# A change to a kernel

A Trainium2 kernel in Tile. Each change is traced through the code before it is run; then its result is given, and at the end why.

## The inputs

From the reference program:

~~~python
D_MODEL = 1024
BATCH = 1
SEQ = 1024
DEPTH = 1
DEC_BATCH = 1
DEC_SEQ = 64
PAST_LEN = 512
CHUNK = 64
N_HEADS_A = 16
N_KV_A = 4
HEAD_DIM_A = 64
GROUP_A = N_HEADS_A // N_KV_A
WINDOW = 128
WINDOW_CHUNKS = WINDOW // CHUNK
BAND = (WINDOW_CHUNKS + 1) * CHUNK
ROT_DIM = HEAD_DIM_A // 4
ROPE_THETA = 500000.0
WIDTH_A = N_HEADS_A * HEAD_DIM_A
KV_WIDTH_A = N_KV_A * HEAD_DIM_A
N_HEADS_B = 8
HEAD_DK_B = 128
HEAD_DV_B = 128
CONV_W = 4
QK_WIDTH_B = N_HEADS_B * HEAD_DK_B
WIDTH_B = N_HEADS_B * HEAD_DV_B
CONV_CH = 2 * QK_WIDTH_B + WIDTH_B
SPLITS = (WIDTH_A, KV_WIDTH_A, KV_WIDTH_A, WIDTH_A, CONV_CH, N_HEADS_B, N_HEADS_B, WIDTH_B, D_MODEL, D_MODEL)
D_IN = sum(SPLITS)
ALPHA = (2.0 * DEPTH) ** 0.25
BETA_INIT = (8.0 * DEPTH) ** -0.25
LN_EPS = 1e-5
RMS_EPS = 1e-6
L2_EPS = 1e-6
NEG_INF = -1e30
kernel_name = "hybrid_swa_sink_gated_deltanet_stream_step"
_first_inputs = setup_inputs
_narrow_inputs = setup_inputs
~~~

The reference program's inputs, by name, type and shape:

~~~text
x_prompt: float32 [1, 1024, 1024]
x_sample: float32 [1, 64, 1024]
cache_attn_k: float32 [1, 128, 4, 64]
cache_attn_v: float32 [1, 128, 4, 64]
state_conv: float32 [1, 3, 3072]
state_delta: float32 [1, 8, 128, 128]
w_in: float32 [1024, 8720]
attn_sinks: float32 [16]
conv_w: float32 [4, 3072]
a_log: float32 [8]
dt_bias: float32 [8]
delta_norm_w: float32 [128]
w_o_attn: float32 [1024, 1024]
w_o_delta: float32 [1024, 1024]
w_out: float32 [1024, 1024]
ln_g: float32 [1024]
ln_b: float32 [1024]
~~~

## The kernel

This version passes the check below. Parts that the changes do not touch are left out, as marked.

~~~python
import itertools
from contextlib import ExitStack, contextmanager
import numpy as np
import concourse.bacc as bacc
import concourse.bass as bass
import concourse.tile as tile
from concourse import mybir
from concourse.bass_utils import run_bass_kernel_spmd
F32 = mybir.dt.float32
F32R = mybir.dt.float32r
I32 = mybir.dt.int32
U8 = mybir.dt.uint8
AF = mybir.ActivationFunctionType
ALU = mybir.AluOpType
AX = mybir.AxisListType
PSUM = bass.MemoryType.PSUM
DRAM = bass.MemoryType.DRAM
D = 1024
SEQ = 1024
DEC = 64
NT = SEQ + DEC
KT = 8
PAST = 512
CH = 64
NCH = SEQ // CH + 1
NPAIR = 4
ALPHA = 2.0 ** 0.25
LN_EPS = 1e-5
RMS_EPS = 1e-6
L2_EPS = 1e-6
GROUPS = ((0, 384), (384, 384), (768, 320))
PBW = 6 * NT
EARLY, LATE = (0, 1, 2, 3, 4, 5, 6, 7), (2, 3, 4, 5, 6, 7, 0, 1)
KW = SEQ + 128 + DEC
NTILE_W = 2 + 8 + 8 + 8 + 8 + 32 + 16
SWAPMASK = [i + 8 if i < 8 else i - 8 if i < 16 else i for i in range(32)]
HS = (slice(0, 64), slice(64, 128))
SHORT = 2200
BLOCKS = 60000
NORM = 8000
STEP = (1800, 1600, 2200)
PROD = 4000
CGROUPS = ((0, 4), (4, 4), (8, 4), (12, 4), (16, 1))
class Build:
    def __init__(self, nc, tc, I, O):
        self.nc, self.tc, self.I, self.O = nc, tc, I, O
        self.n = 0
        self.order = EARLY
        self.hp = 0
        self.wn = 0
    def nm(self, s):
        self.n += 1
        return f"{s}_{self.n}"
    @contextmanager
    def urgent(self):
        tc = self.tc
        p = tc.cur_priority
        tc.cur_priority = self.hp
        yield
        self.hp = tc.cur_priority
        tc.cur_priority = p
    def t(self, pool, shape, tag, dt=F32, bufs=None):
        kw = {} if bufs is None else {"bufs": bufs}
        return pool.tile(shape, dt, tag=tag, name=self.nm(tag), **kw)
    def ps(self, shape=(128, 512)):
        return self.bgp.tile([128, 512], F32, tag="bg", name=self.nm("bg"), bufs=5)
    def pjt(self):
        return self.pjp.tile([128, 512], F32, tag="pj", name=self.nm("pj"), bufs=3)
    def split(self, hi, lo, raw):
        self.nc.scalar.activation(hi, raw, AF.Copy)
        self.nc.vector.tensor_tensor(lo, raw, hi.bitcast(F32), ALU.subtract)
    def rsqrt(self, out, a, tag, w):
        nc = self.nc
        ti = self.t(self.tiny, [128, w], tag + "i", I32)
        tf = self.t(self.tiny, [128, w], tag + "f")
        m = out.shape[0]
        ti, tf = ti[:m], tf[:m]
        nc.vector.tensor_scalar(ti, a.bitcast(I32), 1, None, ALU.logical_shift_right)
        nc.vector.tensor_scalar(out.bitcast(I32), ti, -1.0, float(0x5F3759DF), ALU.mult, ALU.add)
        for _ in range(3):
            nc.vector.tensor_tensor(tf, out, out, ALU.mult)
            nc.vector.scalar_tensor_tensor(tf, tf, -0.5, a, ALU.mult, ALU.mult)
            nc.vector.scalar_tensor_tensor(out, tf, 1.5, out, ALU.add, ALU.mult)
    def mm(self, o, l, r, start=True, stop=True):
        self.tc.keep_in_program_order(self.nc.tensor.matmul(o, l, r, start=start, stop=stop))
    def tr(self, o, x):
        self.tc.keep_in_program_order(self.nc.tensor.transpose(o, x, self.ident))
    def weave(self, chain, fill, scale=1.0):
        tc = self.tc
        need = 0
        base = tc.cur_priority
        lead, rest = base, base + 400_000
        for want in chain:
            lead = tc.cur_priority
            tc.cur_priority = rest
            need += want * scale
            while need > 0:
                n = next(fill, None)
# ... lines 99 to 106 left out
    def drain(work):
        for _ in work:
            pass
    def weights(self, parts=1):
        nc = self.nc
        with self.urgent():
            raw = self.t(self.wp, [128, KT, 128], "wraw", bufs=2)
            hi = self.t(self.wp, [128, KT, 128], "whi", F32R, bufs=2)
            lo = self.t(self.wp, [128, KT, 128], "wlo", F32R, bufs=2)
            for i in range(parts):
                k = slice(i * KT // parts, (i + 1) * KT // parts)
                nc.sync.dma_start(raw[:, k], self.I["w_tiles"][self.wn][:, k])
                self.split(hi[:, k], lo[:, k], raw[:, k])
            self.wn += 1
        return hi, lo
    def mm3(self, ps, hi, lo, kt, a, n, first, last):
        xk = self.ring[kt]
        self.mm(ps, hi[:, kt, :], xk[:, 0, a : a + n], first, False)
        yield n
        self.mm(ps, hi[:, kt, :], xk[:, 1, a : a + n], False, False)
        yield n
        self.mm(ps, lo[:, kt, :], xk[:, 0, a : a + n], False, last)
        yield n
    def project(self, evac, edge=False, w=None):
        hi, lo = w or self.weights()
        pss = [None] * 3
        if edge:
            for g, (a, n) in enumerate(GROUPS):
                pss[g] = self.pjt()
            for i, kt in enumerate(self.order):
                for g, (a, n) in enumerate(GROUPS):
                    yield from self.mm3(pss[g][:, :n], hi, lo, kt, a, n, i == 0, i == KT - 1)
            with self.urgent():
                for g, (a, n) in enumerate(GROUPS):
                    evac(g, a, n, pss[g][:, :n])
        else:
            for g, (a, n) in enumerate(GROUPS):
                ps = self.pjt()
                for kt in range(KT):
                    yield from self.mm3(ps[:, :n], hi, lo, kt, a, n, kt == 0, kt == KT - 1)
                evac(g, a, n, ps[:, :n])
    def load_x(self):
        nc = self.nc
        raw = self.t(self.pl, [128, KT, NT], "pl")
        self.ring = [self.t(self.rp, [128, 2, NT], "ring", F32R) for _ in range(KT)]
        self.w0 = []
        for g, (a, n) in enumerate(GROUPS):
            if g < 2:
                self.w0.append(self.weights(4 if g == 0 else 2))
            step = 1 if g == 0 else 2
            with self.urgent():
                for i, k in enumerate(range(0, KT, step)):
                    q = nc.scalar if i % 2 == 0 else nc.sync
                    q.dma_start(raw[:, k : k + step, a : a + n], self.I["xT"][k : k + step, :, a : a + n].rearrange("k p n -> p k n"))
                for kt in range(KT):
                    xk = self.ring[kt]
                    self.split(xk[:, 0, a : a + n], xk[:, 1, a : a + n], raw[:, kt, a : a + n])
    def fetch(self, src, raw, order=range(KT)):
        for kt in order:
            self.nc.sync.dma_start(raw[kt], src[kt])
    def refill(self, raw, src, order):
        self.order = order
        self.fetch(src, raw, [k for k in order if k < len(raw)])
        w = self.weights()
        raw = list(raw)
        while len(raw) < KT:
            raw.append(self.t(self.wp, [128, NT], "wraw", bufs=2))
            with self.urgent():
                self.fetch(src, raw, (len(raw) - 1,))
        self.reload(raw)
        return w
    def reload(self, raw):
        new = []
        for kt in self.order:
            with self.urgent():
                xk = self.t(self.rp, [128, 2, NT], "ring", F32R)
                self.split(xk[:, 0, :], xk[:, 1, :], raw[kt])
            new.append(xk)
        self.ring = [new[self.order.index(kt)] for kt in range(KT)]
    def consts(self):
        nc, I = self.nc, self.I
        cf = self.t(self.cp, [128, 2 * 128 + 2 * 64], "cf")
        nc.scalar.dma_start(cf, I["cf"])
        c = lambda i: cf[:, i * 128 : (i + 1) * 128]
        self.ident, self.stru2 = c(0), c(1)
        c = lambda i: cf[:, 256 + i * 64 : 256 + (i + 1) * 64]
        self.cmask, self.id64 = (c(i) for i in range(2))
# ... lines 194 to 197 left out
        sm = self.t(self.cp, [128, 24 * 4 + 24 * 3 + 4 + 4 + 1 + 8 + 12], "sm")
# ... lines 199 to 204 left out
        self.nsink = self.t(self.cp, [128, 4, 2], "nsink")
# ... lines 206 to 208 left out
        nc, I = self.nc, self.I
        wt = self.t(self.pl, [128, 2, KT, 272], "pl", F32R)
        hi, lo = wt[:, 0], wt[:, 1]
# ... lines 212 to 220 left out
        self.V = self.t(self.ap, [128, 9, 256], "V")
# ... lines 222 to 235 left out
    def gates(self, abt, cg):
# ... lines 237 to 248 left out
        W = [128, 4, NCH]
# ... lines 250 to 253 left out
        nc.scalar.activation(ex, aa, AF.Exp, scale=-1.0)
        nc.scalar.activation(aa, ex, AF.Ln, bias=1.0)
# ... lines 256 to 268 left out
        ps = self.ps()
# ... lines 270 to 278 left out
    def rope(self, ps, a, n, dst):
        nc = self.nc
        raw, sh = (self.t(self.rq, [128, 384], s, bufs=2) for s in ("rraw", "rsh"))
        nc.scalar.activation(raw[:, :n], ps, AF.Copy)
        nc.vector.stream_shuffle(sh[:, :n], raw[:, :n], SWAPMASK)
        nc.vector.tensor_tensor(sh[:, :n], sh[:, :n], self.sinT[:, a : a + n], ALU.mult)
        nc.vector.tensor_tensor(raw[:, :n], raw[:, :n], self.cosT[:, a : a + n], ALU.mult)
        for o, s, w in dst:
            r, t = raw[:, s : s + w], sh[:, s : s + w]
            if len(o.shape) == 3:
                r, t = (v.rearrange("p (c i) -> p c i", i=CH) for v in (r, t))
            nc.vector.tensor_tensor(o, r, t, ALU.add)
    def branch_a_keys(self):
        nc, I = self.nc, self.I
        self.kT = self.t(self.ap, [128, 2, KW], "kT")
        nc.scalar.dma_start(self.kT[:, :, SEQ : SEQ + 128], I["cache_k"])
        self.cv = self.t(self.ap, [128, 256], "cv")
        nc.scalar.dma_start(self.cv, I["cache_v"])
        self.rqp = rq = self.tc.tile_pool(name="rq", bufs=1)
# ... lines 298 to 301 left out
        for g, (a, n) in enumerate(GROUPS):
            for gp in range(2):
                ps = self.ps()[:, :n]
                for kt in range(KT):
                    self.drain(self.mm3(ps, *self.w0[gp], kt, a, n, kt == 0, kt == KT - 1))
                if g < 2:
                    dst = [(self.kT[:, gp, a : a + n], 0, n)]
                else:
                    w = SEQ - a
                    dst = [(self.kT[:, gp, a:SEQ], 0, w), (self.kT[:, gp, SEQ + 128 : KW], w, n - w)]
                self.rope(ps, a, n, dst)
    def branch_a_project(self, gates):
        nc = self.nc
        self.q = self.t(self.pl, [128, 4, NCH, 2, CH], "pl")
        for t in range(8):
            def ev(g, a, n, ps):
                self.rope(ps, a, n, [(self.q[:, t // 2, a // CH : (a + n) // CH, t % 2, :], 0, n)])
            work = self.project(ev)
            if t == 0:
                self.weave(gates, work)
# ... lines 322 to 324 left out
        for t in range(8):
            def ev(g, a, n, ps):
                th = self.t(self.mp, [128, 384], "gt", bufs=3)
                nc.scalar.activation(th[:, :n], ps, AF.Tanh, scale=0.5)
                nc.vector.scalar_tensor_tensor(self.sz[:, t, a : a + n], th[:, :n], 1.0, ps, ALU.add, ALU.mult)
            self.drain(self.project(ev))
        nc.sync.dma_start(self.O["o_nkp"], self.kT[:, :, SEQ - 128 : SEQ])
        nc.sync.dma_start(self.O["o_nks"], self.kT[:, :, KW - 128 : KW])
        nc.sync.dma_start(self.O["o_nvp"], self.V[:, 7, :])
        nc.sync.dma_start(self.O["o_nvs"][0:64], self.cv[64:128, :])
        nc.sync.dma_start(self.O["o_nvs"][64:128], self.V[0:64, 8, :])
    def gate_project(self, dst):
        nc = self.nc
        for t in range(8):
            def ev(g, a, n, ps):
                th = self.t(self.mp, [128, 384], "gt", bufs=3)
                nc.scalar.activation(th[:, :n], ps, AF.Tanh, scale=0.5)
                nc.sync.dma_start(dst[t, :, a : a + n], th[:, :n])
            yield from self.project(ev)
    def scores(self, cp, gp, hf):
        nc = self.nc
        g = 2 * gp + hf
        h0 = 64 * hf
        if cp == 8:
            spans = [(0, SEQ, 0, SEQ, 192)]
        elif cp == 0:
            spans = [(0, 0, 128, 0, 64), (1, 64, 64, 0, 128)]
        else:
            c = 2 * cp
            spans = [(0, c * 64, 0, (c - 2) * 64, 192), (1, c * 64 + 64, 0, (c - 1) * 64, 192)]
        nb = len(spans)
        mx, nm, es, sm = (self.t(self.at, [128, 2, 2], s, bufs=2) for s in ("mx", "nm", "es", "smm"))
        sc = []
        for u in range(2):
            ps = self.ps()
            for b, qc, off, k0, nk in spans:
                self.mm(
                    ps[:, b * 192 + off : b * 192 + off + nk],
                    self.q[h0 : h0 + 64, 2 * gp + u, qc // CH].rearrange("p i q -> p (i q)"),
                    self.kT[h0 : h0 + 64, gp, k0 : k0 + nk],
                )
            if cp == 0:
                for b, qc, off, k0, nk in spans:
                    nc.vector.tensor_reduce(mx[:, u, b : b + 1], ps[:, b * 192 + off : b * 192 + off + nk], AX.X, ALU.max)
            else:
                nc.vector.tensor_reduce(mx[:, u, :nb], ps[:, : 192 * nb].rearrange("p (b k) -> p b k", k=192), AX.X, ALU.max)
            sc.append(ps)
        ns = self.nsink[:, g, :, None].to_broadcast([128, 2, nb])
        nc.vector.scalar_tensor_tensor(nm[:, :, :nb], mx[:, :, :nb], -0.125, ns, ALU.mult, ALU.min)
        nc.vector.tensor_tensor(es[:, :, :nb], nm[:, :, :nb], ns, ALU.subtract)
        nc.scalar.activation(es[:, :, :nb], es[:, :, :nb], AF.Exp)
        P = self.t(self.at, [128, 2, 384], "P", bufs=2)
        for u in range(2):
            for b, qc, off, k0, nk in spans:
                lo, w = b * 192 + off, nk
                nc.scalar.activation(P[:, u, lo : lo + w], sc[u][:, lo : lo + w], AF.Exp, bias=nm[:, u, b : b + 1], scale=0.125, accum_out=sm[:, u, b : b + 1])
        nc.vector.tensor_tensor(sm[:, :, :nb], sm[:, :, :nb], es[:, :, :nb], ALU.add)
        nc.vector.reciprocal(sm[:, :, :nb], sm[:, :, :nb])
        for u in range(2):
            for b, qc, off, k0, nk in spans:
                lo, w = b * 192 + off, nk
                nc.vector.tensor_scalar(P[:, u, lo : lo + w], P[:, u, lo : lo + w], sm[:, u, b : b + 1], None, ALU.mult)
        return P
    def flip(self, cp, P):
        nc = self.nc
        PT = self.t(self.at, [128, 3, 2, 128], "PT", bufs=2)
        if cp == 0:
            parts = [(1, 128, 64), (2, 256, 128)]
        elif cp == 8:
            parts = [(0, 0, 128), (1, 128, 64)]
        else:
            parts = [(0, 0, 128), (1, 128, 128), (2, 256, 128)]
        for u in range(2):
            ps = self.pjt() if u else self.ps()
            for j, c0, w in parts:
                self.tr(ps[:w, j * 128 : (j + 1) * 128], P[:, u, c0 : c0 + w])
            ev = nc.vector.tensor_copy if u else nc.scalar.copy
            if 0 < cp < 8:
                ev(PT[:, :, u, :], ps[:, :384].rearrange("p (j m) -> p j m", m=128))
            else:
                for j, c0, w in parts:
                    ev(PT[:w, j, u, :], ps[:w, j * 128 : (j + 1) * 128])
        return PT
    def values(self, cp, gp, hf, PT, o):
        g = 2 * gp + hf
        vs = slice(g * 64, g * 64 + 64)
        r = lambda j, p: PT[p, j].rearrange("p u m -> p (u m)")
        full, lw, up = slice(0, 128), slice(0, 64), slice(64, 128)
        if cp == 8:
            terms = [[(self.cv[:, vs], r(0, full)), (self.V[lw, 8, vs], r(1, lw))]]
        elif cp == 0:
            terms = [[(self.V[lw, 0, vs], r(1, lw))], [(self.V[:, 0, vs], r(2, full))]]
        else:
            terms = [
                [(self.V[:, cp - 1, vs], r(0, full)), (self.V[lw, cp, vs], r(1, lw))],
                [(self.V[:, cp, vs], r(2, full)), (self.V[up, cp - 1, vs], r(1, up))],
            ]
        for b, tl in enumerate(terms):
            for i, (l, rr) in enumerate(tl):
                self.mm(o[b][HS[hf], :256], l, rr, i == 0, i == len(tl) - 1)
    def attention(self):
        nc = self.nc
        units = [(cp, gp, hf) for cp in range(9) for gp in range(2) for hf in range(2)]
        P, PT, o = {}, {}, None
        for i in range(len(units) + 2):
            if i > 1:
                cp, gp, hf = unit = units[i - 2]
                n = 1 if cp == 8 else 2
                if hf == 0:
                    o = [self.ps() for _ in range(n)]
                self.values(cp, gp, hf, PT.pop(unit), o)
                if hf == 1:
                    s = self.sz[:, 4 * gp : 4 * gp + 4, 128 * cp : 128 * cp + 64 * n].rearrange("p t (b q) -> p t b q", q=64)
                    for b in range(n):
                        nc.vector.tensor_tensor(s[:, :, b], o[b][:, :256].rearrange("p (t q) -> p t q", q=64), s[:, :, b], ALU.mult)
                    if gp == 1 and cp in (3, 7, 8):
                        lo, hi = {3: (0, 512), 7: (512, 1024), 8: (1024, NT)}[cp]
                        nc.sync.dma_start(self.prodA[:, :, lo:hi].rearrange("t p n -> p t n"), self.sz[:, :, lo:hi])
            if 0 < i <= len(units):
                unit = units[i - 1]
                PT[unit] = self.flip(unit[0], P.pop(unit))
            if i < len(units):
                P[units[i]] = self.scores(*units[i])
            yield 10100
    def pair_project(self, p, qkv):
        nc = self.nc
        for s in range(3):
            for h in range(2):
                ct = 8 * s + 2 * p + h
                prev = [None]
                def ev(g, a, n, ps, s=s, h=h, ct=ct, prev=prev):
                    pre = self.t(self.bp, [128, 390], "pre", bufs=2)
                    if g == 0:
                        nc.gpsimd.memset(pre[:, 0:3], 0.0)
                    else:
                        nc.gpsimd.tensor_copy(pre[:, 0:3], prev[0][:, 384:387])
                    if g < 2:
                        nc.scalar.activation(pre[:, 3 : 3 + n], ps, AF.Copy)
                        w = n
                    else:
                        nc.scalar.activation(pre[:, 3:259], ps[:, :256], AF.Copy)
                        nc.gpsimd.tensor_copy(pre[:, 259:262], self.sconv[:, ct, :])
                        nc.scalar.activation(pre[:, 262:326], ps[:, 256:320], AF.Copy)
                        w = 323
                        nc.gpsimd.tensor_copy(self.ncv[:, ct, 0, :], pre[:, 256:259])
                        nc.gpsimd.tensor_copy(self.ncv[:, ct, 1, :], pre[:, 323:326])
                    acc = self.t(self.bp, [128, 384], "acc", bufs=2)
                    th = self.t(self.mp, [128, 384], "gt", bufs=3)
                    cw = lambda j: self.convw[:, ct, j : j + 1]
                    nc.scalar.activation(acc[:, :w], pre[:, 0:w], AF.Copy, scale=cw(0))
                    for j in range(1, 4):
                        nc.vector.scalar_tensor_tensor(acc[:, :w], pre[:, j : j + w], cw(j), acc[:, :w], ALU.mult, ALU.add)
                    nc.scalar.activation(th[:, :w], acc[:, :w], AF.Tanh, scale=0.5)
                    for i, m in ((0, n),) if g < 2 else ((0, 256), (259, 64)):
                        c = (a + (i and 256)) // CH
                        o = qkv[:, s, c : c + m // CH, h, :]
                        v = lambda x: x[:, i : i + m].rearrange("p (c t) -> p c t", t=CH)
                        nc.vector.scalar_tensor_tensor(o, v(th), 1.0, v(acc), ALU.add, ALU.mult)
                    prev[0] = pre
                yield from self.project(ev)
                self.ready[p] += 1
    def zb_project(self, p):
        nc = self.nc
        for h in range(2):
            def ev(g, a, n, ps):
                th = self.t(self.mp, [128, 384], "gt", bufs=3)
                nc.scalar.activation(th[:, :n], ps, AF.Tanh, scale=0.5)
                nc.vector.scalar_tensor_tensor(th[:, :n], th[:, :n], 1.0, ps, ALU.add, ALU.mult)
                nc.sync.dma_start(self.zsd[2 * p + h, :, a : a + n], th[:, :n])
            yield from self.project(ev, edge=(p == NPAIR - 1 and h == 1))
    def decay(self, p, grp):
        nc = self.nc
        c0, n = grp
        S = [128, n, 64]
        gm = self.t(self.bp, [128, 4, 64], "w1k", bufs=3)
        nc.gpsimd.tensor_tensor(gm[:, :n], self.cmask[:, None, :].to_broadcast(S), self.g[:, p, c0 : c0 + n, None].to_broadcast(S), ALU.mult)
        ps = self.ps()
        self.mm(ps[:, : n * 64], self.stru2, gm[:, :n].rearrange("p c i -> p (c i)"))
        dt = self.t(self.bp, [128, 4, 64], "w1k", bufs=3)
        nc.scalar.activation(dt[:, :n].rearrange("p c i -> p (c i)"), ps[:, : n * 64], AF.Exp)
        nc.gpsimd.tensor_tensor(dt[:, :n], dt[:, :n], self.cmask[:, None, :].to_broadcast(S), ALU.mult)
        return dt
    def products(self, grp, qkv, d, dt):
        nc = self.nc
        c0, n = grp
        cs = slice(c0, c0 + n)
        S = [128, n, 64]
        ps = self.ps()
        for i in range(n):
            c = c0 + i
            for h in range(2):
                self.mm(ps[HS[h], i * 128 : i * 128 + 128], qkv[:, 1, c, h], qkv[:, 0:2, c, h])
        pv = ps[:, : n * 128].rearrange("p (c s i) -> p c s i", s=2, i=64)
        dg = self.t(self.bp, [128, 4, 64], "w1k", bufs=3)
        nc.vector.tensor_tensor(dg[:, :n], pv[:, :, 1, :], self.id64[:, None, :].to_broadcast(S), ALU.mult)
        nc.vector.tensor_reduce(d["ss"][:, cs], dg[:, :n], AX.X, ALU.add)
        nc.vector.tensor_tensor(d["P"][:, cs], pv[:, :, 0, :], dt[:, :n], ALU.mult)
        nc.vector.tensor_tensor(d["MT"][:, cs], pv[:, :, 1, :], dt[:, :n], ALU.mult)
    def blocks(self, p, d):
        nc = self.nc
        MT = d["MT"]
        W = [128, NCH]
        rk, F, nF, nk = (self.t(self.bp, W, s, bufs=2) for s in ("rk", "F", "nF", "nk"))
        ss = d["ss"]
        nc.vector.tensor_scalar(ss, ss, 4 * L2_EPS, None, ALU.add)
        self.rsqrt(rk, ss, "r17", NCH)
        nc.vector.scalar_tensor_tensor(nk, ss, 0.5, rk, ALU.mult, ALU.mult)
        nc.vector.tensor_tensor(F, rk, rk, ALU.mult)
        nc.vector.tensor_tensor(F, F, self.beta[:, p], ALU.mult)
        nc.vector.tensor_scalar(nF, F, -1.0, None, ALU.mult)
        d["F"], d["nk"] = F, nk
        nc.vector.tensor_tensor(MT, MT, nF[:, :, None].to_broadcast([128, NCH, 64]), ALU.mult)
        w2 = lambda: self.t(self.bp, [128, 512], "t2k", bufs=6)
        z = w2()
        nc.gpsimd.memset(z, 0.0)
        zi = z.rearrange("p (i c) -> p i c", c=32)[:, :, :NCH]
        for b in range(4):
            blk = MT[:, :, 16 * b : 16 * b + 16].rearrange("p c i -> p i c")
            if b == 0:
                nc.vector.tensor_scalar(zi, blk, self.m4[:, 0:1], None, ALU.mult)
            else:
                nc.vector.scalar_tensor_tensor(zi, blk, self.m4[:, b : b + 1], zi, ALU.mult, ALU.add)
        mu = w2()
        nc.vector.transpose(mu, z)
        mu = mu.rearrange("p (i b j) -> p i b j", b=2, j=16)
        tf = w2()
        nc.gpsimd.memset(tf, 0.0)
        T = tf.rearrange("p (b i j) -> p b i j", b=2, j=16)
        for b in range(2):
            nc.gpsimd.memset(tf[:, 256 * b : 256 * b + 256 : 17], 1.0)
        tmp = w2().rearrange("p (b i j) -> p b i j", b=2, j=16)
        for i in range(1, 16):
            t = tmp[:, :, :i, :i]
            nc.vector.tensor_tensor(t, T[:, :, :i, :i].rearrange("p b j c -> p b c j"),
                                    mu[:, i, :, None, :i].to_broadcast([128, 2, i, i]), ALU.mult)
            nc.vector.tensor_reduce(T[:, :, i, :i], t, AX.X, ALU.add)
        for nm, pat in (("XC", "p b i j -> p j b i"), ("UC", "p b i j -> p i b j")):
            a, o = w2(), self.t(self.bp, [128, 512], nm, bufs=1)
            nc.scalar.activation(a.rearrange("p (x b y) -> p x b y", b=2, y=16), T.rearrange(pat), AF.Copy)
            nc.vector.transpose(o, a)
            d[nm] = o.rearrange("p (j c) -> p c j", c=32)
    def prep(self, p, grp, qkv, d, e):
        nc = self.nc
        c0, n = grp
        cs = slice(c0, c0 + n)
        q2, k2, v2 = (qkv[:, s] for s in range(3))
        MT = d["MT"]
        X, V = (self.t(self.bp, [128, 4, 32], s) for s in ("X", "V"))
        Y = self.t(self.bp, [128, 4, 32], "Y", bufs=2)
        U, P = (self.t(self.bp, [128, 4, 128], s, bufs=2) for s in ("U", "PB"))
        Q = [slice(32 * k, 32 * k + 32) for k in range(4)]
        def spread(dst, src, m, w):
            S = [128, n, m.shape[1], w]
            nc.gpsimd.tensor_tensor(dst[:, :n].rearrange("p c (b j) -> p c b j", j=w), src[:, :, None, :].to_broadcast(S),
                                    m[:, None, :, None].to_broadcast(S), ALU.mult)
        def mul(l, r, quads=(0, 1, 2, 3), shift=0):
            ps = self.ps()
            for i in range(n):
                for q in quads:
                    self.mm(ps[Q[q + shift], i * 32 : i * 32 + 32], l(q, i), r[Q[q], i, :])
            return ps[:, : n * 32].rearrange("p (c i) -> p c i", i=32)
        def turn(t):
            ps = self.ps()
            for i in range(n):
                self.tr(ps[:, i * 128 : (i + 1) * 128], t[:, c0 + i].rearrange("p h t -> p (h t)"))
            return ps[:, : n * 128].rearrange("p (c d) -> p c d", d=128)
        B = [128, n, 128]
        spread(X, d["XC"][:, cs], self.m16, 16)
        spread(V, d["UC"][:, cs], self.m16, 16)
        ps = turn(k2)
        e["kd"] = self.t(self.bp, [128, 4, 128], "t2k", bufs=6)
        nc.vector.tensor_tensor(e["kd"][:, :n], ps, self.kd[:, p, cs, None].to_broadcast(B), ALU.mult)
        yield SHORT
        y = mul(lambda q, i: MT[Q[q], c0 + i, 32 * (q % 2) : 32 * (q % 2) + 32], X)
        nc.scalar.activation(Y[:, :n], y, AF.Copy)
        yield SHORT
        zu = mul(lambda q, i: Y[Q[q], i, :], V)
        z = mul(lambda q, i: V[Q[q], i, :], Y)
        nc.vector.copy_predicated(X[:, :n], self.masks[:, 0, None, :].to_broadcast([128, n, 32]), z)
        nc.vector.copy_predicated(V[:, :n], self.masks[:, 1, None, :].to_broadcast([128, n, 32]), zu)
        ps = turn(v2)
        e["vs"] = self.t(self.bp, [128, 4, 128], "t2k", bufs=6)
        nc.vector.tensor_tensor(e["vs"][:, :n], ps, d["nk"][:, cs, None].to_broadcast(B), ALU.mult)
        yield SHORT
        y = mul(lambda q, i: MT[Q[q], c0 + i, 32:64], X, (0, 2), 1)
        spread(U, V[:, :n], self.m32, 32)
        spread(P, d["P"][:, cs], self.m64, 64)
        e["P"] = P
        Y = self.t(self.bp, [128, 4, 32], "Y", bufs=2)
        for q in (1, 3):
            nc.scalar.activation(Y[Q[q], :n], y[Q[q]], AF.Copy)
        yield SHORT
        zu = mul(lambda q, i: Y[Q[q], i, :], V, (1, 3), -1)
        for q in (0, 2):
            nc.vector.tensor_copy(U[Q[q], :n, 32 * q + 32 : 32 * q + 64], zu[Q[q]])
        e["U"] = U
        ps = turn(q2)
        junk = self.t(self.bp, [128, 128], "junk", bufs=1)
        for i in range(n):
            nc.scalar.activation(junk, ps[:, i], AF.Square, accum_out=d["ssq"][:, c0 + i : c0 + i + 1])
        yield SHORT
    def step(self, p, c, i, e, qkv, S, d, out):
        nc = self.nc
        q2, k2 = qkv[:, 0], qkv[:, 1]
        if S is not None:
            ks = self.ps()
            for h in range(2):
                self.mm(ks[HS[h], 0:128], k2[:, c, h], S[:, h, :])
            for h in range(2):
                self.mm(ks[HS[h], 128:256], q2[:, c, h], S[:, h, :])
            R = self.t(self.bp, [128, 128], "R", bufs=2)
            nc.vector.scalar_tensor_tensor(R, ks[:, 0:128], self.negc[:, p, c : c + 1], e["vs"][:, i], ALU.mult, ALU.add)
            qs = self.t(self.bp, [128, 128], "qs", bufs=2)
            nc.scalar.activation(qs, ks[:, 128:256], AF.Copy, scale=self.egc[:, p, c : c + 1])
            yield STEP[0]
        else:
            R = e["vs"][:, i]
        vt = self.ps()
        self.mm(vt[:, 0:128], e["U"][:, i, :], R)
        vn = self.t(self.bp, [128, 128], "vn", bufs=2)
        nc.scalar.activation(vn, vt[:, 0:128], AF.Copy, scale=d["F"][:, c : c + 1])
        yield STEP[1]
        Sn = self.t(self.bp, [128, 2, 128], "S", bufs=2)
        for h in range(2):
            kv = self.ps()
            self.mm(kv[:, 0:128], e["kd"][HS[h], i, :], vn[HS[h], :])
            if S is None:
                nc.vector.tensor_copy(Sn[:, h], kv[:, 0:128])
            else:
                nc.vector.scalar_tensor_tensor(Sn[:, h], S[:, h], self.egl[h][:, p, c : c + 1], kv[:, 0:128], ALU.mult, ALU.add)
        pv = self.ps()
        self.mm(pv[:, 0:128], e["P"][:, i, :], vn)
        o = q2[:, c].rearrange("p h t -> p (h t)")
        pvv = pv[:, 0:128]
        if S is None:
            nc.vector.tensor_copy(o, pvv)
        else:
            nc.vector.tensor_tensor(o, qs, pvv, ALU.add)
        junk = self.t(self.bp, [128, 128], "junk", bufs=1)
        nc.scalar.activation(junk, o, AF.Square, accum_out=d["sso"][:, c : c + 1])
        out.append(Sn)
        yield STEP[2]
    def ahead(self, p, qkv, d):
        nc = self.nc
        for s in ("ss", "ssq", "sso"):
            d[s] = self.t(self.bp, [128, NCH], s, bufs=2)
        d["S0"] = self.t(self.bp, [128, 2, 128], "S0")
        nc.sync.dma_start(d["S0"], self.I["state_delta"][2 * p : 2 * p + 2].rearrange("h d e -> d h e"))
        for s in ("P", "MT"):
            d[s] = self.t(self.bp, [128, NCH, 64], s, bufs=1)
        dt = self.decay(p, CGROUPS[0])
        yield PROD
        for gi, grp in enumerate(CGROUPS):
            nxt = self.decay(p, CGROUPS[gi + 1]) if gi < 4 else None
            self.products(grp, qkv, d, dt)
            dt = nxt
            yield PROD
        self.blocks(p, d)
        yield BLOCKS
    def steps(self, p, qkv, d):
        nc = self.nc
        e = {}
        yield from self.prep(p, CGROUPS[0], qkv, d, e)
        out = [None]
        for gi, (c0, n) in enumerate(CGROUPS):
            nxt = {}
            side = self.prep(p, CGROUPS[gi + 1], qkv, d, nxt) if gi < 4 else iter(())
            for i in range(n):
                S = d["S0"] if gi == 4 else out[-1]
                for want in self.step(p, c0 + i, i, e, qkv, S, d, out):
                    next(side, None)
                    yield want
            self.drain(side)
            e = nxt
            if gi >= 3:
                nc.scalar.dma_start(self.O["o_nd"][gi - 3, 2 * p : 2 * p + 2].rearrange("h d e -> d h e"), out[-1])
    def norm(self, p, qkv, d):
        nc = self.nc
        ssq, sso = d["ssq"], d["sso"]
        rq, ro = (self.t(self.bp, [128, NCH], s, bufs=2) for s in ("rq", "ro"))
        nc.vector.tensor_scalar(ssq, ssq, 4 * L2_EPS, None, ALU.add)
        self.rsqrt(rq, ssq, "r17", NCH)
# ... lines 707 to 713 left out
        yield NORM
        for c0, n in CGROUPS:
            on, zs = (self.t(self.bp, [128, 4, 128], "t2k", bufs=6) for _ in range(2))
            zv = zs.rearrange("p c d -> p (c d)")[:, : n * 128].rearrange("p (h m) -> p h m", h=2)
            hc = (slice(2 * p, 2 * p + 2), slice(None), slice(c0 * 64, (c0 + n) * 64))
            nc.scalar.dma_start(zv, self.zsd[hc].rearrange("h p m -> p h m"))
            for i in range(n):
                c = c0 + i
                nc.scalar.activation(on[:, i], q2[:, c].rearrange("p h t -> p (h t)"), AF.Copy, scale=ro[:, c : c + 1])
            yield SHORT
            ps = self.ps()
# ... lines 725 to 734 left out
    def both(a, b):
        a = iter(a)
        for w in b:
            yield from itertools.islice(a, 2)
            yield w
        yield from a
    def out_a(self, w):
        nc = self.nc
        for t in range(8):
            def ev(g, a, n, ps):
                tg = self.t(self.mp, [128, 384], "gt", bufs=3)
                nc.sync.dma_start(tg[:, :n], self.gA[t, :, a : a + n])
                nc.vector.scalar_tensor_tensor(tg[:, :n], tg[:, :n], 1.0, ps, ALU.add, ALU.mult)
                nc.sync.dma_start(self.hA[t, :, a : a + n], tg[:, :n])
            yield from self.project(ev, edge=t in (0, 7), w=None if t else w)
    def out_b(self, w):
# ... lines 751 to 753 left out
        for t in range(8):
            def ev(g, a, n, ps):
                tg = self.t(self.mp, [128, 384], "gt", bufs=3)
                ha = self.t(self.fp, [128, 384], "ha", bufs=2)
                nc.sync.dma_start(ha[:, :n], self.hA[t, :, a : a + n])
                nc.sync.dma_start(tg[:, :n], self.gB[t, :, a : a + n])
                nc.vector.scalar_tensor_tensor(tg[:, :n], tg[:, :n], 1.0, ps, ALU.add, ALU.mult)
                nc.vector.tensor_tensor(self.h[:, t, a : a + n], ha[:, :n], tg[:, :n], ALU.add)
# ... lines 762 to 769 left out
        nc, I = self.nc, self.I
# ... lines 771 to 824 left out
    def run(self):
        tc = self.tc
        with ExitStack() as es:
            pool = lambda name, **kw: es.enter_context(tc.tile_pool(name=name, bufs=1, **kw))
            self.cp = pool("cp")
            self.tiny = pool("tiny")
            self.rp = es.enter_context(tc.tile_pool(name="rp", bufs=8))
# ... lines 832 to 835 left out
            self.prodA, self.prodB, self.gA, self.gB, self.zsd, self.hA = (
                dp.tile([8, 128, NT], F32, tag=s, name=s) for s in ("prodA", "prodB", "gA_d", "gB_d", "zs_d", "hA_d"))
            self.hp = tc.cur_priority
            tc.cur_priority = self.hp + 1_000_000
            with tc.tile_pool(name="mp", bufs=1) as self.mp:
                with tc.tile_pool(name="pla", bufs=2) as self.pl:
                    self.load_x()
                    self.consts()
                    with tc.tile_pool(name="ap", bufs=1) as self.ap:
# ... lines 845 to 847 left out
                        with tc.tile_pool(name="at", bufs=1) as self.at:
                            self.weave(self.attention(), gates)
                        self.drain(gates)
                with tc.tile_pool(name="plb", bufs=2) as self.plb:
                    with tc.tile_pool(name="bp", bufs=1) as self.bp:
# ... lines 853 to 867 left out
                with tc.tile_pool(name="plc", bufs=2) as self.pl:
                    with tc.tile_pool(name="fp", bufs=1) as self.fp:
                        self.drain(self.out_b(w))
                        self.final()
OUTS = {
# ... lines 873 to 880 left out
def q_channels():
    t = []
    for gp in range(2):
        for i in range(4):
            t.append(np.concatenate([np.arange(64) + 64 * (4 * (2 * gp + hf) + i) for hf in range(2)]))
    return t
# ... lines 887 to 900 left out
    same = (i[:, None] // 64) == (i[None, :] // 64)
# ... lines 902 to 909 left out
    cmask, id64 = f(j >= p), f(p == j)
# ... lines 911 to 916 left out
def kernel(x_prompt, x_sample, cache_attn_k, cache_attn_v, state_conv, state_delta, w_in, attn_sinks, conv_w,
# ... lines 918 to 922 left out
    qc = q_channels()
# ... lines 924 to 932 left out
    tiles = [lay(w[:, np.concatenate(cols)], len(cols))]
    tiles.append(lay(a(w_o_attn)[np.concatenate(qc)], 8))
    tiles.append(lay(a(w_o_delta), 8))
    ev, od = np.arange(0, 8, 2), np.arange(1, 8, 2)
# ... lines 937 to 963 left out
    I = {k: nc.dram_tensor(k, v.shape, mybir.dt.from_np(v.dtype), kind="ExternalInput").ap() for k, v in ins.items()}
    O = {k: nc.dram_tensor(k, s, F32, kind="ExternalOutput").ap() for k, s in OUTS.items()}
# ... lines 966 to 969 left out
    nk = lambda v: c(v.reshape(2, 64, 2, 128).transpose(3, 2, 0, 1)).reshape(1, 128, 4, 64)
# ... lines 971 to 975 left out
~~~

## The check

Each version is built for the chip and then run in the instruction-level simulator with its race detector on. The run must end, and the outputs must be finite and agree with the reference within bounds. A version can fail by a data race, a semaphore race, a deadlock, NaN or inf, wrong values, a read of memory that it has not written, or a refusal by the build. The simulator fills memory that was never written with NaN and refuses most reads of bytes that still belong to an earlier tile. Tile gives a tile its slot at its first write; tiles of one tag take their slots in the order in which the code first writes them, while other ready work may be reordered; a deadlock over slots is found when the kernel is built. The race detector takes semaphore waits and drains, with what follows from them, as order. Queue order serves between TensorE's matmuls and transposes, except in the row-tile case below; on another engine it does not order a compute instruction's write after an earlier compute instruction's read, whatever the distance. It also counts as data races, when nothing orders them, two engines on one PSUM bank and 32-partition quadrant, reads included; two matmuls from different row tiles of one tiling mode into one bank and quadrant; and two Pool instructions in which different Q7 cores both read or both write the same 16 partitions, the cores being counted from each operand's start partition. A wait on an engine's compute instruction covers its earlier compute instructions. Most reads of SBUF or PSUM bytes last written under another tensor's name are refused, padding included.

## Change 1, to the kernel above

~~~diff
--- before.py
+++ after.py
@@ -1,5 +1,5 @@
 import itertools
-from contextlib import ExitStack, contextmanager
+from contextlib import ExitStack, contextmanager, nullcontext
 import numpy as np
 import concourse.bacc as bacc
 import concourse.bass as bass
@@ -36,7 +36,7 @@
 SWAPMASK = [i + 8 if i < 8 else i - 8 if i < 16 else i for i in range(32)]
 HS = (slice(0, 64), slice(64, 128))
 SHORT = 2200
-BLOCKS = 60000
+BLOCKS = (65000, 65000, 65000, 70000)
 NORM = 8000
 STEP = (1800, 1600, 2200)
 PROD = 4000
@@ -127,12 +127,12 @@
         yield n
         self.mm(ps, lo[:, kt, :], xk[:, 0, a : a + n], False, last)
         yield n
-    def project(self, evac, edge=False, w=None):
+    def project(self, evac, edge=False, w=None, soon=False):
         hi, lo = w or self.weights()
         pss = [None] * 3
         if edge:
             for g, (a, n) in enumerate(GROUPS):
-                pss[g] = self.pjt()
+                pss[g] = self.ps() if w else self.pjt()
             for i, kt in enumerate(self.order):
                 for g, (a, n) in enumerate(GROUPS):
                     yield from self.mm3(pss[g][:, :n], hi, lo, kt, a, n, i == 0, i == KT - 1)
@@ -144,7 +144,8 @@
                 ps = self.pjt()
                 for kt in range(KT):
                     yield from self.mm3(ps[:, :n], hi, lo, kt, a, n, kt == 0, kt == KT - 1)
-                evac(g, a, n, ps[:, :n])
+                with self.urgent() if soon else nullcontext():
+                    evac(g, a, n, ps[:, :n])
     def load_x(self):
         nc = self.nc
         raw = self.t(self.pl, [128, KT, NT], "pl")
@@ -341,10 +342,8 @@
                 nc.scalar.activation(th[:, :n], ps, AF.Tanh, scale=0.5)
                 nc.sync.dma_start(dst[t, :, a : a + n], th[:, :n])
             yield from self.project(ev)
-    def scores(self, cp, gp, hf):
-        nc = self.nc
-        g = 2 * gp + hf
-        h0 = 64 * hf
+    def scores(self, cp, gp, u):
+        nc = self.nc
         if cp == 8:
             spans = [(0, SEQ, 0, SEQ, 192)]
         elif cp == 0:
@@ -354,36 +353,35 @@
             spans = [(0, c * 64, 0, (c - 2) * 64, 192), (1, c * 64 + 64, 0, (c - 1) * 64, 192)]
         nb = len(spans)
         mx, nm, es, sm = (self.t(self.at, [128, 2, 2], s, bufs=2) for s in ("mx", "nm", "es", "smm"))
-        sc = []
-        for u in range(2):
-            ps = self.ps()
-            for b, qc, off, k0, nk in spans:
+        sc = [self.ps() for _ in range(2)]
+        for b, qc, off, k0, nk in spans:
+            for hf in range(2):
                 self.mm(
-                    ps[:, b * 192 + off : b * 192 + off + nk],
-                    self.q[h0 : h0 + 64, 2 * gp + u, qc // CH].rearrange("p i q -> p (i q)"),
-                    self.kT[h0 : h0 + 64, gp, k0 : k0 + nk],
+                    sc[hf][:, b * 192 + off : b * 192 + off + nk],
+                    self.q[HS[hf], 2 * gp + u, qc // CH].rearrange("p i q -> p (i q)"),
+                    self.kT[HS[hf], gp, k0 : k0 + nk],
                 )
+        for hf, ps in enumerate(sc):
             if cp == 0:
                 for b, qc, off, k0, nk in spans:
-                    nc.vector.tensor_reduce(mx[:, u, b : b + 1], ps[:, b * 192 + off : b * 192 + off + nk], AX.X, ALU.max)
+                    nc.vector.tensor_reduce(mx[:, hf, b : b + 1], ps[:, b * 192 + off : b * 192 + off + nk], AX.X, ALU.max)
             else:
-                nc.vector.tensor_reduce(mx[:, u, :nb], ps[:, : 192 * nb].rearrange("p (b k) -> p b k", k=192), AX.X, ALU.max)
-            sc.append(ps)
-        ns = self.nsink[:, g, :, None].to_broadcast([128, 2, nb])
+                nc.vector.tensor_reduce(mx[:, hf, :nb], ps[:, : 192 * nb].rearrange("p (b k) -> p b k", k=192), AX.X, ALU.max)
+        ns = self.nsink[:, 2 * gp : 2 * gp + 2, u, None].to_broadcast([128, 2, nb])
         nc.vector.scalar_tensor_tensor(nm[:, :, :nb], mx[:, :, :nb], -0.125, ns, ALU.mult, ALU.min)
         nc.vector.tensor_tensor(es[:, :, :nb], nm[:, :, :nb], ns, ALU.subtract)
         nc.scalar.activation(es[:, :, :nb], es[:, :, :nb], AF.Exp)
         P = self.t(self.at, [128, 2, 384], "P", bufs=2)
-        for u in range(2):
+        for hf, ps in enumerate(sc):
             for b, qc, off, k0, nk in spans:
-                lo, w = b * 192 + off, nk
-                nc.scalar.activation(P[:, u, lo : lo + w], sc[u][:, lo : lo + w], AF.Exp, bias=nm[:, u, b : b + 1], scale=0.125, accum_out=sm[:, u, b : b + 1])
+                k = slice(b * 192 + off, b * 192 + off + nk)
+                nc.scalar.activation(P[:, hf, k], ps[:, k], AF.Exp, bias=nm[:, hf, b : b + 1], scale=0.125, accum_out=sm[:, hf, b : b + 1])
         nc.vector.tensor_tensor(sm[:, :, :nb], sm[:, :, :nb], es[:, :, :nb], ALU.add)
         nc.vector.reciprocal(sm[:, :, :nb], sm[:, :, :nb])
-        for u in range(2):
+        for hf in range(2):
             for b, qc, off, k0, nk in spans:
-                lo, w = b * 192 + off, nk
-                nc.vector.tensor_scalar(P[:, u, lo : lo + w], P[:, u, lo : lo + w], sm[:, u, b : b + 1], None, ALU.mult)
+                k = slice(b * 192 + off, b * 192 + off + nk)
+                nc.vector.tensor_scalar(P[:, hf, k], P[:, hf, k], sm[:, hf, b : b + 1], None, ALU.mult)
         return P
     def flip(self, cp, P):
         nc = self.nc
@@ -394,49 +392,48 @@
             parts = [(0, 0, 128), (1, 128, 64)]
         else:
             parts = [(0, 0, 128), (1, 128, 128), (2, 256, 128)]
-        for u in range(2):
-            ps = self.pjt() if u else self.ps()
+        for hf in range(2):
+            ps = self.pjt() if hf else self.ps()
             for j, c0, w in parts:
-                self.tr(ps[:w, j * 128 : (j + 1) * 128], P[:, u, c0 : c0 + w])
-            ev = nc.vector.tensor_copy if u else nc.scalar.copy
+                self.tr(ps[:w, j * 128 : (j + 1) * 128], P[:, hf, c0 : c0 + w])
+            ev = nc.vector.tensor_copy if hf else nc.scalar.copy
             if 0 < cp < 8:
-                ev(PT[:, :, u, :], ps[:, :384].rearrange("p (j m) -> p j m", m=128))
+                ev(PT[:, :, hf, :], ps[:, :384].rearrange("p (j m) -> p j m", m=128))
             else:
                 for j, c0, w in parts:
-                    ev(PT[:w, j, u, :], ps[:w, j * 128 : (j + 1) * 128])
+                    ev(PT[:w, j, hf, :], ps[:w, j * 128 : (j + 1) * 128])
         return PT
-    def values(self, cp, gp, hf, PT, o):
-        g = 2 * gp + hf
-        vs = slice(g * 64, g * 64 + 64)
-        r = lambda j, p: PT[p, j].rearrange("p u m -> p (u m)")
+    def values(self, cp, gp, u, PT, o):
         full, lw, up = slice(0, 128), slice(0, 64), slice(64, 128)
         if cp == 8:
-            terms = [[(self.cv[:, vs], r(0, full)), (self.V[lw, 8, vs], r(1, lw))]]
+            terms = [[(self.cv, full, 0), (self.V[:, 8], lw, 1)]]
         elif cp == 0:
-            terms = [[(self.V[lw, 0, vs], r(1, lw))], [(self.V[:, 0, vs], r(2, full))]]
+            terms = [[(self.V[:, 0], lw, 1)], [(self.V[:, 0], full, 2)]]
         else:
             terms = [
-                [(self.V[:, cp - 1, vs], r(0, full)), (self.V[lw, cp, vs], r(1, lw))],
-                [(self.V[:, cp, vs], r(2, full)), (self.V[up, cp - 1, vs], r(1, up))],
+                [(self.V[:, cp - 1], full, 0), (self.V[:, cp], lw, 1)],
+                [(self.V[:, cp], full, 2), (self.V[:, cp - 1], up, 1)],
             ]
         for b, tl in enumerate(terms):
-            for i, (l, rr) in enumerate(tl):
-                self.mm(o[b][HS[hf], :256], l, rr, i == 0, i == len(tl) - 1)
+            for i, (v, p, j) in enumerate(tl):
+                for hf in range(2):
+                    g = 2 * gp + hf
+                    self.mm(o[HS[hf], 256 * b + 128 * u : 256 * b + 128 * u + 128], v[p, g * 64 : g * 64 + 64], PT[p, j, hf], i == 0, i == len(tl) - 1)
     def attention(self):
         nc = self.nc
-        units = [(cp, gp, hf) for cp in range(9) for gp in range(2) for hf in range(2)]
+        units = [(cp, gp, u) for cp in range(9) for gp in range(2) for u in range(2)]
         P, PT, o = {}, {}, None
         for i in range(len(units) + 2):
             if i > 1:
-                cp, gp, hf = unit = units[i - 2]
+                cp, gp, u = unit = units[i - 2]
                 n = 1 if cp == 8 else 2
-                if hf == 0:
-                    o = [self.ps() for _ in range(n)]
-                self.values(cp, gp, hf, PT.pop(unit), o)
-                if hf == 1:
+                if u == 0:
+                    o = self.ps()
+                self.values(cp, gp, u, PT.pop(unit), o)
+                if u == 1:
                     s = self.sz[:, 4 * gp : 4 * gp + 4, 128 * cp : 128 * cp + 64 * n].rearrange("p t (b q) -> p t b q", q=64)
                     for b in range(n):
-                        nc.vector.tensor_tensor(s[:, :, b], o[b][:, :256].rearrange("p (t q) -> p t q", q=64), s[:, :, b], ALU.mult)
+                        nc.vector.tensor_tensor(s[:, :, b], o[:, 256 * b : 256 * b + 256].rearrange("p (t q) -> p t q", q=64), s[:, :, b], ALU.mult)
                     if gp == 1 and cp in (3, 7, 8):
                         lo, hi = {3: (0, 512), 7: (512, 1024), 8: (1024, NT)}[cp]
                         nc.sync.dma_start(self.prodA[:, :, lo:hi].rearrange("t p n -> p t n"), self.sz[:, :, lo:hi])
@@ -491,16 +488,21 @@
                 nc.scalar.activation(th[:, :n], ps, AF.Tanh, scale=0.5)
                 nc.vector.scalar_tensor_tensor(th[:, :n], th[:, :n], 1.0, ps, ALU.add, ALU.mult)
                 nc.sync.dma_start(self.zsd[2 * p + h, :, a : a + n], th[:, :n])
-            yield from self.project(ev, edge=(p == NPAIR - 1 and h == 1))
-    def decay(self, p, grp):
-        nc = self.nc
+            last = p == NPAIR - 1
+            yield from self.project(ev, edge=last and h == 1, soon=last)
+    def logs(self, p, grp):
         c0, n = grp
         S = [128, n, 64]
-        gm = self.t(self.bp, [128, 4, 64], "w1k", bufs=3)
-        nc.gpsimd.tensor_tensor(gm[:, :n], self.cmask[:, None, :].to_broadcast(S), self.g[:, p, c0 : c0 + n, None].to_broadcast(S), ALU.mult)
+        gm = self.t(self.bp, [128, 4, 64], "w1k", bufs=4)
+        self.nc.gpsimd.tensor_tensor(gm[:, :n], self.cmask[:, None, :].to_broadcast(S), self.g[:, p, c0 : c0 + n, None].to_broadcast(S), ALU.mult)
+        return gm
+    def decay(self, grp, gm):
+        nc = self.nc
+        n = grp[1]
+        S = [128, n, 64]
         ps = self.ps()
         self.mm(ps[:, : n * 64], self.stru2, gm[:, :n].rearrange("p c i -> p (c i)"))
-        dt = self.t(self.bp, [128, 4, 64], "w1k", bufs=3)
+        dt = self.t(self.bp, [128, 4, 64], "w1k", bufs=4)
         nc.scalar.activation(dt[:, :n].rearrange("p c i -> p (c i)"), ps[:, : n * 64], AF.Exp)
         nc.gpsimd.tensor_tensor(dt[:, :n], dt[:, :n], self.cmask[:, None, :].to_broadcast(S), ALU.mult)
         return dt
@@ -515,7 +517,7 @@
             for h in range(2):
                 self.mm(ps[HS[h], i * 128 : i * 128 + 128], qkv[:, 1, c, h], qkv[:, 0:2, c, h])
         pv = ps[:, : n * 128].rearrange("p (c s i) -> p c s i", s=2, i=64)
-        dg = self.t(self.bp, [128, 4, 64], "w1k", bufs=3)
+        dg = self.t(self.bp, [128, 4, 64], "w1k", bufs=4)
         nc.vector.tensor_tensor(dg[:, :n], pv[:, :, 1, :], self.id64[:, None, :].to_broadcast(S), ALU.mult)
         nc.vector.tensor_reduce(d["ss"][:, cs], dg[:, :n], AX.X, ALU.add)
         nc.vector.tensor_tensor(d["P"][:, cs], pv[:, :, 0, :], dt[:, :n], ALU.mult)
@@ -619,7 +621,7 @@
             nc.vector.tensor_copy(U[Q[q], :n, 32 * q + 32 : 32 * q + 64], zu[Q[q]])
         e["U"] = U
         ps = turn(q2)
-        junk = self.t(self.bp, [128, 128], "junk", bufs=1)
+        junk = self.t(self.bp, [128, 4, 64], "w1k", bufs=4).rearrange("p c i -> p (c i)")[:, :128]
         for i in range(n):
             nc.scalar.activation(junk, ps[:, i], AF.Square, accum_out=d["ssq"][:, c0 + i : c0 + i + 1])
         yield SHORT
@@ -660,7 +662,7 @@
             nc.vector.tensor_copy(o, pvv)
         else:
             nc.vector.tensor_tensor(o, qs, pvv, ALU.add)
-        junk = self.t(self.bp, [128, 128], "junk", bufs=1)
+        junk = self.t(self.bp, [128, 4, 64], "w1k", bufs=4).rearrange("p c i -> p (c i)")[:, :128]
         nc.scalar.activation(junk, o, AF.Square, accum_out=d["sso"][:, c : c + 1])
         out.append(Sn)
         yield STEP[2]
@@ -672,15 +674,20 @@
         nc.sync.dma_start(d["S0"], self.I["state_delta"][2 * p : 2 * p + 2].rearrange("h d e -> d h e"))
         for s in ("P", "MT"):
             d[s] = self.t(self.bp, [128, NCH, 64], s, bufs=1)
-        dt = self.decay(p, CGROUPS[0])
+        gm = self.logs(p, CGROUPS[0])
+        yield PROD
+        dt = self.decay(CGROUPS[0], gm)
+        gm = self.logs(p, CGROUPS[1])
         yield PROD
         for gi, grp in enumerate(CGROUPS):
-            nxt = self.decay(p, CGROUPS[gi + 1]) if gi < 4 else None
+            nxt = self.decay(CGROUPS[gi + 1], gm) if gi < 4 else None
             self.products(grp, qkv, d, dt)
             dt = nxt
+            if gi < 3:
+                gm = self.logs(p, CGROUPS[gi + 2])
             yield PROD
         self.blocks(p, d)
-        yield BLOCKS
+        yield BLOCKS[p]
     def steps(self, p, qkv, d):
         nc = self.nc
         e = {}
~~~

### Trace

1. Hunks in order.
- `nullcontext` import; `BLOCKS` becomes a tuple.
- `project`: new `soon`; edge tiles come from tag "bg" (5 slots) when `w` is given; `evac` may run under `urgent`.
- `scores`: the unit is (cp, gp, u), the inner index `hf`; two "bg" tiles; new `nsink` slice.
- `flip`: `u` renamed `hf`.
- `values`, `attention`: `o` is one "bg" tile in place of `n`; the groups are 128 columns wide.
- `zb_project`: passes `soon=last`.
- `decay` split into `logs` and `decay`; tag "w1k" goes from 3 to 4 slots; both `junk` tiles move to "w1k".
- `ahead`: one more `yield`, `logs` runs ahead, `BLOCKS[p]`.

2. `project`. In `out_a`, t=0 has `edge` and `w`, so three "bg" tiles of five are written, and all are freed by `evac`. At t=7, `w=None`, so "pj" is used as before. `urgent` changes priorities only. What else holds "bg" at that time lies in `run`, partly left out. `BLOCKS[p]` has 4 entries for p=0..3; its other uses, if any, are left out.

3. `scores`, banks. `HS[0]` reads partitions 0-63 and `HS[1]` reads 64-127, which are two row tiles issued alternately. Do they meet in a bank? They write `sc[0]` and `sc[1]`, two live tiles in two banks. Each matmul is a single group with start and stop. The columns for cp=1 are 0:192 and 192:384, within 512.

4. `scores`, indices. The old unit read `nsink[:, 2gp+hf, u]` over u. The new one reads `nsink[:, 2gp:2gp+2, u]` over hf, shape [128,2,1] broadcast to [128,2,nb]. That is the same element for each (hf, u). For cp=0, `P` is written at 128:192 and 192:320, and `flip` reads 128:192 and 256:384 through `parts`. The span (1, 64, 64, 0, 128) has `off`=64, so its columns are 192+64=256 to 384, not 192:320. With that correction the reads equal the writes.

5. "bg" slots in `attention`. Trip i=2, unit (0,0,0): `o` takes 1, `flip` 1, `scores` 2, total 4. Trip i=3 keeps `o` for u=1 and then frees it through the `sz` multiply. `sc` and the flip tile are freed by reads that need no later slot. The old code held two `o` tiles, so demand falls by one.

6. `values`, layout. Old `o[b]` columns were u*128+m. New ones are 256b+128u+m, and the `sz` multiply reads 256b:256b+256 as (t q). The layout matches, the maximum column is 512, and cp=8 writes and reads 0:256.

7. `values`, written-bits. The Trainium skill, "PSUM — Partial Sum Buffer", states that a first matmul clears the bits of the whole bank on the quadrants it writes and leaves the data. Order for cp=1, u=0:
- b=0, i=0: hf0 starts on quadrants 0-1, hf1 starts on quadrants 2-3, columns 0:128.
- b=0, i=1: both add, since neither start touched the other's quadrants.
- b=1, i=0: the starts clear the bits of a finished group.
- b=1, i=1: both add on columns 256:384.

Unit u=1 repeats this at 128:256 and 384:512. `keep_in_program_order` is applied to every matmul, and no group is open when another starts in its quadrants. The sums are right.

8. `values`, row tiles. The operand partitions for 0<cp<8 are, per hf: `full` (b0), `lw` (b0), `full` (b1), `up` (b1).
- `self.V[:, cp][lw, ...]` with `PT[lw, 1, hf]` has K=64, start partition 0, M=64.
- `self.V[:, cp-1][up, ...]` with `PT[up, 1, hf]` has K=64, start partition 64, M=64.

These are two row tiles of one tiling mode. In the old code `lw` wrote `o[0]` and `up` wrote `o[1]`, from `o = [self.ps() for _ in range(n)]`, so they used separate banks. Now `o = self.ps()` is one [128,512] fp32 tile, 2 KiB per partition, one bank. For hf=0 both write `o[HS[0], ...]`, quadrants 0-1: `lw` at columns 0:128, `up` at 256:384. The Trainium skill, "PSUM — Partial Sum Buffer", states that different row tiles may not access one bank together, that software must synchronise them, and that such a collision was measured for one tiling mode in one bank and quadrant.

9. Is there an order between the two? The TensorE stream for unit (1,0,0) is: full0, full1, lw0, lw1, full0, full1, up0, up1.
- Two full-array matmuls sit between lw1 and up0, in program order only. The check accepts queue order between TensorE instructions except across row tiles of one tiling mode in one bank and quadrant.
- Tile gives two TensorE instructions into one bank of one tile queue order and no wait.
- `up0` reads `PT[up, 1, 0]`, written by `nc.scalar.copy` in `flip`. That copy covers all of `PT[:, :, 0, :]` and was already awaited by the first matmul. It follows the transposes of this unit, which come before all eight matmuls, so it orders nothing after lw0.
- `V` was written long before.
- No other engine reads `o` until u=1 ends.

No wait follows from lw0 and precedes up0. The pair is unordered on every schedule, first at trip i=6, unit (1,0,0). The reverse pair, `up` of u=0 against `lw` of u=1, also shares the bank, though waits for the next `PT` may cover it.

10. cp=0 and cp=8 use only `lw` and `full`, so no second row tile of the K=64 mode appears there. The first four units pass this point.

11. "w1k" in `ahead`, first writes in order: gm0, dt0, gm1, then dt1, dg0, gm2.
- At dg0: gm0 and gm1 are freed by their matmuls, dt0 and dt1 are live, so 3 are in use.
- gm2 makes at most 4, and dt0 and dg0 free within `products`.
- gi=1: dt2, dg1, gm3. gi=2: dt3, dg2, gm4. gi=3: dt4 from gm4, dg3. gi=4: dg4.

Each `decay` receives the `gm` of its own group: gi+1 uses the `logs` call for gi+1, and n=1 holds for group 4.

12. `junk` on "w1k". It is only written, [:, :128] of 256 columns, and frees after its activations. If `steps` of one pair is woven with `ahead` of another, held tiles across a `yield` are dt and gm, 2 of 4, leaving room. The weaving is in `run`, left out. SBUF grows by 1024 bytes and loses the 512-byte "junk" tag, a net 512 per partition; the total cannot be formed.

13. Weighing. Indices, written-bits and slots close in steps 3 to 7, 11 and 12. A build refusal for space is possible but unsupported by the printed lines. The fault of steps 8 and 9 is certain by the check's own rule: the `lw` and `up` matmuls write one bank and the same quadrants with only queue order between them. The forecast is a data race on the bank of `o` at cp=1.

Verdict before the run: it fails with a data race (chance of passing: 17 in 100).

### Result

The version failed with a data race.

~~~text
PsumBankConflict: PSUM bank conflict (core 0): PE WRITE(bg_321_2690) and the earlier PE WRITE(bg_321_2690) both use PSUM bank 4, partitions 0-31, and nothing orders them: the earlier instruction is PE instruction #1748 and engine PE is only synchronized with PE instructions through #1714. PSUM collision: two Tensor Engine matmuls from different row tiles (stationary operands at SBUF partitions 0 and 64, tiling mode 64x64) write the same PSUM bank quadrant (partitions 0-63 and 0-63) without ordering. The PE array runs different row tiles of one tiling mode concurrently; on trn2 this is NRT error 1004 (PSUM_COLLISION) at 4 or more fp32 columns per matmul and silently wrong sums at 1-2 columns.
Prior Instruction I-2693 :  PE Matmult out=[dt.float32@bg_321_2690_set:[[512, 64], [1, 128]]] in=[dt.float32@PT_306_2616_set+256:[[768, 64], [1, 128]], dt.float32@V_48_414_set+256:[[2304, 64], [1, 64]]] start_tensor_calc=False stop_tensor_calc=True tile_size=(64, 64) tile_position=(0, 0) 
Current Instruction I-2697 :  PE Matmult out=[dt.float32@bg_321_2690_set+256:[[512, 64], [1, 128]]] in=[dt.float32@PT_306_2616_set+49408:[[768, 64], [1, 128]], dt.float32@V_48_414_set+147456:[[2304, 64], [1, 64]]] start_tensor_calc=False stop_tensor_calc=True tile_size=(64, 64) tile_position=(64, 0) 
~~~

## Trying a fix

Steps 8 and 9 found this. I-2693 is `lw` (stationary at partition 0) and I-2697 is `up` (partition 64), both on bg_321_2690, bank 4; PE is synchronized only through #1714, short of #1748. The repair gives each `b` its own bank.

~~~diff
--- before.py
+++ after.py
@@ -419,5 +419,5 @@
                 for hf in range(2):
                     g = 2 * gp + hf
-                    self.mm(o[HS[hf], 256 * b + 128 * u : 256 * b + 128 * u + 128], v[p, g * 64 : g * 64 + 64], PT[p, j, hf], i == 0, i == len(tl) - 1)
+                    self.mm(o[b][HS[hf], 128 * u : 128 * u + 128], v[p, g * 64 : g * 64 + 64], PT[p, j, hf], i == 0, i == len(tl) - 1)
     def attention(self):
         nc = self.nc
@@ -429,10 +429,10 @@
                 n = 1 if cp == 8 else 2
                 if u == 0:
-                    o = self.ps()
+                    o = [self.ps() for _ in range(n)]
                 self.values(cp, gp, u, PT.pop(unit), o)
                 if u == 1:
                     s = self.sz[:, 4 * gp : 4 * gp + 4, 128 * cp : 128 * cp + 64 * n].rearrange("p t (b q) -> p t b q", q=64)
                     for b in range(n):
-                        nc.vector.tensor_tensor(s[:, :, b], o[:, 256 * b : 256 * b + 256].rearrange("p (t q) -> p t q", q=64), s[:, :, b], ALU.mult)
+                        nc.vector.tensor_tensor(s[:, :, b], o[b][:, :256].rearrange("p (t q) -> p t q", q=64), s[:, :, b], ALU.mult)
                     if gp == 1 and cp in (3, 7, 8):
                         lo, hi = {3: (0, 512), 7: (512, 1024), 8: (1024, NT)}[cp]
~~~

`lw` now writes only `o[0]` and `up` only `o[1]`, for both values of `u`, so the two K=64 row tiles share no live bank. The peak in `attention` becomes two `o` tiles, one flip tile and two score tiles: five of five "bg" slots, as in the kernel before the change. SBUF is untouched. The remaining risk is a later fault in the moved "w1k" tiles or the "bg" edge tiles, partly behind left-out lines. Chance of passing: 83 in 100.

The patched version passed the check.

The run confirms the forecast: with `o[0]` and `o[1]` in separate banks, the version builds, runs and agrees with the reference; it was not run on a chip. The patch cures the fault. It gives up the single `o` tile per pair of `cp` and `gp`, except at `cp == 8`, so the peak of five "bg" slots returns. The other parts of the change stay and passed together; none was tested alone.

## Why change 1 failed

The rule comes from the message and the Trainium skill, "PSUM — Partial Sum Buffer": different row tiles of one mode that write one bank and quadrant need synchronisation, disjoint columns included. Before the change `o = [self.ps() for _ in range(n)]` gave each `b` its own bank.

An overlap would harm a chip; whether the matmuls between `lw` and `up` prevent one was not run.

The trace in hindsight. Steps 8 and 9 decided it, naming the reported pair: lw0 against up0 in unit (1,0,0).

Step 4 has one false figure: `P` written at "192:320" for cp=0. The true range is 256:384, as the step itself corrects. Step 9 calls the two `full` matmuls "full-array": each takes all 128 rows but a stationary operand of only 64 columns, `v[p, g * 64 : g * 64 + 64]`; the verdict does not rest on it.

The space doubt of steps 12 and 13 is settled: both the failing and the patched version built. Steps 2 and 12 rested on left-out lines of `run` and `out_b`; the patched version keeps those edits and passed. The fall in demand that step 5 counts is taken back by the second `o` tile. Step 9's second pair, `up` of u=0 against `lw` of u=1, is not reported and is absent from the patched version, where they use `o[1]` and `o[0]`. Step 7's sums with both `b` groups in one bank were never compared with the reference.

To carry over. When a change merges PSUM tiles into one bank, list for each matmul into it the tiling mode, the operands' start partition and the output quadrants. Two row tiles of one mode in one bank and the same quadrant need separate tiles, a wait or an explicit drain, even at disjoint columns and with other matmuls in between.
